# A change to a kernel

A Trainium2 kernel in Tile for eight cores. Each change is traced through the code before it is run; then its result is given, and at the end why.

## The inputs

From the reference program:

~~~python
D_MODEL = 2048
BATCH = 1
SEQ = 512
DEPTH = 1
CTX_LEN = 256
GRID_W = 64
N_MIXERS = 2
N_HEADS = 16
HEAD_DIM = D_MODEL // N_HEADS
WIN_ROWS = 8
WIN_COLS = 16
Q_COLS = 16
K_COLS = Q_COLS + WIN_COLS
POOL_WINDOWS = (2, 4, 8, 16)
N_POOL_GROUPS = len(POOL_WINDOWS)
POOL_GROUP = D_MODEL // N_POOL_GROUPS
D_FF = -(-8 * D_MODEL // (3 * 256)) * 256
N_ADA = 6
LN_EPS = 1e-5
DN_ALPHA = (2 * DEPTH) ** 0.25
DN_BETA = (8 * DEPTH) ** -0.25
N_NA_LAYERS = len([i for i in range(DEPTH) if i % N_MIXERS == 0])
N_POOL_LAYERS = DEPTH - N_NA_LAYERS
kernel_name = "hybrid_natten_pool_deepnorm_dit"
_drawn_inputs = setup_float32
def setup_float32(seed: int = 0) -> dict:
    key = jax.random.key(0)
    ks = jax.random.split(key, 20)
    f32 = jnp.float32
    def nrm(k, shape, s):
        return jax.random.normal(k, shape, f32) * s
    v_scale = jnp.concatenate([jnp.ones((2 * D_MODEL,), f32), jnp.full((D_MODEL,), DN_BETA, f32)])
    return {
        "x": nrm(ks[0], (BATCH, SEQ, D_MODEL), 1.0),
        "c": nrm(ks[1], (BATCH, D_MODEL), 1.0),
        "ctx": nrm(ks[2], (BATCH, CTX_LEN, D_MODEL), 1.0),
        "c_ctx": nrm(ks[3], (D_MODEL,), 1.0),
        "ada_w": nrm(ks[4], (DEPTH, D_MODEL, N_ADA * D_MODEL), 0.5 * D_MODEL ** -0.5),
        "ada_b": nrm(ks[5], (DEPTH, N_ADA * D_MODEL), 0.02),
        "ln_mix_g": 1.0 + nrm(ks[6], (DEPTH, D_MODEL), 0.02),
        "ln_mix_b": nrm(ks[7], (DEPTH, D_MODEL), 0.02),
        "ln_ffn_g": 1.0 + nrm(ks[8], (DEPTH, D_MODEL), 0.02),
        "ln_ffn_b": nrm(ks[9], (DEPTH, D_MODEL), 0.02),
        "na_w_qkv": nrm(ks[10], (N_NA_LAYERS, D_MODEL, 3 * D_MODEL), D_MODEL ** -0.5) * v_scale,
        "na_w_o": nrm(ks[11], (N_NA_LAYERS, D_MODEL, D_MODEL), DN_BETA * D_MODEL ** -0.5),
        "na_rpb": nrm(ks[12], (N_NA_LAYERS, N_HEADS, 2 * WIN_ROWS - 1, 2 * WIN_COLS - 1), 0.1),
        "pool_w": nrm(ks[13], (N_POOL_LAYERS, N_POOL_GROUPS, POOL_GROUP, POOL_GROUP), DN_BETA * POOL_GROUP ** -0.5),
        "pool_scale": 1.0 + nrm(ks[14], (N_POOL_LAYERS, D_MODEL), 0.05),
        "ffn_w_in": nrm(ks[15], (DEPTH, D_MODEL, 2 * D_FF), D_MODEL ** -0.5),
        "ffn_w_out": nrm(ks[16], (DEPTH, D_FF, D_MODEL), DN_BETA * D_FF ** -0.5),
    }
def setup_float32(seed=0):
    import zlib
    import numpy as np
    out = dict(_drawn_inputs(seed))
    spreads = {}
    factors = {'ctx': 7.255,
     'c_ctx': 3.069,
     'ada_b': 6.55,
     'ln_mix_g': 2.779,
     'ln_mix_b': 2.808,
     'ln_ffn_g': 23.764,
     'ln_ffn_b': 22.959,
     'na_rpb': 200.0}
    for name, (base, spread) in spreads.items():
        noise = np.random.default_rng([zlib.crc32(name.encode()), seed]).standard_normal(out[name].shape)
        drawn = base * np.exp(spread * noise) if base else spread * noise
        out[name] = __import__('jax').numpy.asarray(drawn.astype(out[name].dtype))
    for name, factor in factors.items():
        out[name] = (out[name] * factor).astype(out[name].dtype)
    return out
def setup_inputs():
    return {k: jnp.asarray(v).astype(jnp.bfloat16) for k, v in setup_float32(0).items()}
~~~

## The kernel

This version passes the check below.

~~~python
from contextlib import ExitStack
import concourse.bass as bass
from concourse import mybir
AXES = ("core_a", "core_b", "hbm")
GROUPS = [list(range(8))]
BF = mybir.dt.bfloat16
F32 = mybir.dt.float32
ACTF = mybir.ActivationFunctionType
ALU = mybir.AluOpType
ENG = mybir.EngineType
AX = mybir.AxisListType
ALPHA = 2.0 ** 0.25
EPS = 1e-5
NEG = -1e30
D = 2048
KT = 16
FF = 704
NWARM = 3
def input_shard_spec():
    return {
        "ctx": (None, None, AXES),
        "na_rpb": (None, AXES, None, None),
        "na_w_o": (None, None, AXES),
        "ffn_w_out": (None, AXES, None),
    }
def kernel(tc, ins, outs):
    nc = tc.nc
    out = outs[0]
    with ExitStack() as st:
        pp = st.enter_context(tc.sbuf_pool(name="persist", bufs=1))
        ps = st.enter_context(tc.psum_pool(name="psum", bufs=1))
        dp = st.enter_context(tc.tile_pool(name="dram", bufs=1, space=bass.MemoryType.DRAM))
        est = ExitStack()
        ep = est.enter_context(tc.sbuf_pool(name="early", bufs=1))
        def bank(shape, dt=F32, name="bk"):
            return ps.tile(shape, dt, tag="b", bufs=6, name=name)
        def abank(shape, dt=F32, name="ab"):
            return ps.tile(shape, dt, tag="a", bufs=2, name=name)
        st.enter_context(tc.manual_schedule(engines={ENG.PE, ENG.SP, ENG.Activation, ENG.DVE}))
        pid = nc.sync.partition_id()
        trig = []
        def behind(ins_, op, reason, cls=mybir.DependencyClass.NoSync):
            tc.add_manual_dep(ins_, op.ins.name, mybir.DependencyInfo(cls, mybir.DependencyReason.DATA), reason=reason)
        def xchg(dst, src, stream, after=None, **kw):
            with tc.collective(replica_groups=GROUPS, shared_outs=[dst], sems=1, stream=stream) as cc_:
                if after is not None:
                    behind(cc_.barrier_signals[0], after, "ready signal behind an urgent send")
                (recv,) = cc_.sems
                inc = cc_.remote_dma_broadcast_einops(dst, src, remote_sem=recv, **kw)
                trig.append(cc_.last_trigger)
                cc_.wait_inc(recv, inc, acquire=[dst])
        def xchg_cut(pairs, stream, **kw):
            with tc.collective(replica_groups=GROUPS, shared_outs=[d for d, _ in pairs], sems=len(pairs),
                               stream=stream) as cc_:
                incs = [cc_.remote_dma_broadcast_einops(d, s, remote_sem=recv, **kw)
                        for (d, s), recv in zip(pairs, cc_.sems)]
                for (d, _), recv, inc in zip(pairs, cc_.sems, incs):
                    cc_.wait_inc(recv, inc, acquire=[d])
        onesf = pp.tile([128, 128], F32, name="onesf")
        ident = pp.tile([128, 128], BF, name="ident")
        rep16 = pp.tile([16, 128], BF, name="rep16")
        blkq = pp.tile([128, 128], F32, name="blkq")
        ones_row = pp.tile([1, 128], BF, name="ones_row")
        epsc = pp.tile([128, 3], F32, name="epsc")
        epsk = pp.tile([128, 3], F32, name="epsk")
        neghalf = pp.tile([128, 1], F32, name="neghalf")
        pad = pp.tile([16, 2, 64], BF, name="pad")
        rpb = pp.tile([16, 2, 31], BF, name="rpb")
        mk16 = pp.tile([16, 3, 32], BF, name="mk16")
        c_sb = pp.tile([128, 2, 16], BF, name="c_sb")
        cs = ep.tile([128, 2, 256], BF, name="cs")
        nc.scalar.dma_start(out=cs[:], in_=ins["ctx"][0].rearrange("(t p) d -> p t d", p=128))
        nc.scalar.dma_start(out=c_sb[:, 0, :], in_=ins["c"][0].rearrange("(p t) -> p t", t=16))
        nc.scalar.dma_start(out=c_sb[:, 1, :], in_=ins["c_ctx"].rearrange("(p t) -> p t", t=16))
        nc.gpsimd.memset(rpb[:], 0.0)
        nc.gpsimd.memset(pad[:], 0.0)
        nc.gpsimd.memset(ones_row[:], 1.0)
        nc.gpsimd.memset(onesf[:], 1.0)
        nc.gpsimd.affine_select(out=ident[:], in_=onesf[:], pattern=[[1, 128]], compare_op=ALU.is_equal,
                                fill=0.0, base=0, channel_multiplier=-1)
        nc.gpsimd.affine_select(out=rep16[:], in_=onesf[0:16, :], pattern=[[0, 8], [1, 16]], compare_op=ALU.is_equal,
                                fill=0.0, base=0, channel_multiplier=-1)
        nc.gpsimd.memset(blkq[:], 1.0 / D)
        nc.gpsimd.affine_select(out=blkq[:], in_=blkq[:], pattern=[[-8, 16], [0, 8]], compare_op=ALU.is_ge,
                                fill=0.0, base=0, channel_multiplier=1)
        nc.gpsimd.affine_select(out=blkq[:], in_=blkq[:], pattern=[[8, 16], [0, 8]], compare_op=ALU.is_ge,
                                fill=0.0, base=7, channel_multiplier=-1)
        nc.gpsimd.memset(neghalf[:], -0.5)
        nc.gpsimd.memset(epsc[:], 0.0)
        nc.gpsimd.memset(epsk[:], 0.0)
        nc.gpsimd.memset(epsk[:, 1:2], 256.0 * EPS)
        nc.gpsimd.memset(epsc[:, 1:2], EPS)
        nc.gpsimd.memset(mk16[:], 0.0)
        for s, j in ((0, 0), (1, 1), (2, 3)):
            m = mk16[:, s, :]
            if j == 1:
                nc.gpsimd.affine_select(out=m, in_=m, pattern=[[1, 32]], compare_op=ALU.is_ge, fill=NEG,
                                        base=0, channel_multiplier=-1)
                nc.gpsimd.affine_select(out=m, in_=m, pattern=[[-1, 32]], compare_op=ALU.is_ge, fill=NEG,
                                        base=15, channel_multiplier=1)
            elif j == 0:
                nc.gpsimd.affine_select(out=m, in_=m, pattern=[[1, 32]], compare_op=ALU.is_ge, fill=NEG,
                                        base=8, channel_multiplier=-1)
                nc.gpsimd.affine_select(out=m[:, 16:32], in_=m[:, 16:32], pattern=[[-1, 16]], compare_op=ALU.is_ge,
                                        fill=NEG, base=7 - 16, channel_multiplier=1)
            else:
                nc.gpsimd.affine_select(out=m[:, 0:16], in_=m[:, 0:16], pattern=[[1, 16]], compare_op=ALU.is_ge,
                                        fill=NEG, base=-8, channel_multiplier=-1)
                nc.gpsimd.affine_select(out=m, in_=m, pattern=[[-1, 32]], compare_op=ALU.is_ge, fill=NEG,
                                        base=23, channel_multiplier=1)
        nc.scalar.dma_start(out=rpb[1:16], in_=ins["na_rpb"][0].rearrange("h d x -> d h x"))
        nc.gpsimd.tensor_copy(pad[:, :, 17:48], rpb[:, :, ::-1])
        adaw = ins["ada_w"][0].rearrange("(p t) (s c) -> p t s c", t=16, s=6)
        adab = ins["ada_b"].rearrange("o (s c) -> o s c", s=6)
        cols = bass.ds(pid * 256, 256)
        ada1 = []
        def load_ada1(i):
            for s in range(2):
                t = ep.tile([128, 4, 256], BF, tag="ada", bufs=12, name="ada1")
                if i < 3:
                    nc.sync.dma_start(out=t[:], in_=adaw[:, 4 * i:4 * i + 4, s, cols])
                ada1.append(t)
            if i == 3:
                for u in range(2):
                    for s in range(2):
                        nc.sync.dma_start(out=ada1[6 + s][:, 2 * u:2 * u + 2],
                                          in_=adaw[:, 12 + 2 * u:14 + 2 * u, s, cols])
        xs = ep.tile([128, 4, 256], BF, name="xs")
        abrow = pp.tile([1, 2, 256], BF, name="abrow")
        accz = pp.tile([128, 4, 256], BF, name="accz")
        nc.gpsimd.memset(accz[:], 0.0)
        load_ada1(0)
        nc.sync.dma_start(out=xs[:], in_=ins["x"][0].rearrange("(t p) d -> p t d", p=128)[:, :, cols])
        load_ada1(1)
        load_ada1(2)
        nc.sync.dma_start(out=abrow[:], in_=adab[:, 0:2, cols])
        load_ada1(3)
        wq_d = ins["na_w_qkv"][0].rearrange("(k p) (s c) -> k p s c", p=128, s=3)
        wqkv = ep.tile([128, KT, 3, 256], BF, name="wqkv")
        KORD = [2 * R + i for i in range(2) for R in range(8)]
        wload = [nc.sync.dma_start(out=wqkv[:, kt], in_=wq_d[kt, :, :, cols]) for kt in KORD[:10]]
        scr = dp.tile([2, 16, 64], BF, name="scr")
        th = pp.tile([128, 2, 16], F32, name="th")
        nc.scalar.activation(th[:], c_sb[:], ACTF.Tanh, scale=0.5)
        nc.scalar.dma_start(out=scr[:].rearrange("h d x -> d h x"), in_=pad[:])
        bt = pp.tile([128, 2, 512], BF, name="bt")
        sap = scr[:]
        for h in range(2):
            nc.sync.dma_start(out=bt[:, h], in_=bass.AP(sap.tensor, sap.offset + 1024 * h + 49,
                                                        [[64, 8], [1, 16], [1, 512]]))
        for kt in KORD[10:]:
            nc.sync.dma_start(out=wqkv[:, kt], in_=wq_d[kt, :, :, cols])
        sc = pp.tile([128, 16, 2], BF, name="sc")
        s1 = pp.tile([128, 2, 16], F32, name="s1")
        nc.vector.scalar_tensor_tensor(s1[:], th[:], 1.0, c_sb[:], ALU.add, ALU.mult)
        nc.vector.tensor_scalar(sc[:].rearrange("p t v -> p v t"), s1[:], 0.5, None, ALU.mult)
        scf = pp.tile([128, 16], F32, name="scf")
        nc.vector.tensor_scalar(scf[:], s1[:, 0], 0.5, None, ALU.mult)
        onesb = pp.tile([128, 128], BF, name="onesb")
        nc.gpsimd.memset(onesb[:], 1.0)
        scz = pp.tile([128, 16, 32], BF, name="scz")
        nc.gpsimd.memset(scz[:], 0.0)
        nc.vector.tensor_copy(scz[:, :, 0:1], sc[:, :, 0:1])
        pm = abank([128, 2, 2, 2], name="pm")
        pts = [bank([128, 768], BF, name=f"pt{i}") for i in range(2)]
        first = True
        for t in range(16):
            for s in range(2):
                for i in range(2):
                    nc.tensor.matmul(pm[:, s, i], ada1[2 * (t // 4) + s][:, t % 4, i * 128:(i + 1) * 128], sc[:, t, :],
                                     start=first, stop=False, skip_group_check=True)
                    first = False
            if t == 7:
                for i in range(2):
                    for q in range(4):
                        nc.tensor.transpose(pts[i][:, q * 128:(q + 1) * 128], xs[:, q, i * 128:(i + 1) * 128],
                                            ident[:])
        for s in range(2):
            for i in range(2):
                nc.tensor.matmul(pm[:, s, i], abrow[:, s, i * 128:(i + 1) * 128], ones_row[:, 0:2],
                                 start=False, stop=True, skip_group_check=True)
        hx = [ep.tile([128, 8, 512], BF, name=f"hx{i}") for i in range(2)]
        hxcb = pp.tile([128, 2, 2048], BF, tag="hxc", bufs=1, name="hxcb")
        hxc = [hxcb[:, i].rearrange("p (R c) -> p R c", R=8) for i in range(2)]
        hm = [ep.tile([128, 512], BF, name=f"hm{i}") for i in range(2)]
        hc = [ep.tile([128, 256], BF, name=f"hc{i}") for i in range(2)]
        def x_copy(i, half):
            ho = hm[i][:].rearrange("p (o r c) -> p r o c", o=8, r=8)
            pi = pts[i][:, 0:512].rearrange("p (r o c) -> p r o c", r=8, o=8)
            o = slice(4 * half, 4 * half + 4)
            (nc.scalar.copy if half else nc.vector.tensor_copy)(ho[:, :, o], pi[:, :, o])
        def x_send(i):
            x_copy(i, 0)
            x_copy(i, 1)
            xchg(hx[i][:], hm[i][:], "j2" if i else "j0", repeat="R p f -> S p R f")
        x_copy(0, 0)
        x_copy(0, 1)
        xchg(hx[0][:, :, 0:256], hm[0][:, 0:256], "j0", repeat="R p f -> S p R f")
        mods = pp.tile([128, 8], F32, name="mods")
        mod = pp.tile([128, 8, 8], F32, name="mod")
        nc.scalar.copy(mods[:, 0:4], pm[:, 0].rearrange("p i v -> p (i v)"))
        mop = nc.vector.tensor_scalar(mods[:, 4:8], pm[:, 1].rearrange("p i v -> p (i v)"), 1.0, None, ALU.add)
        tc.add_manual_dep(wload[2].ins, mop.ins.name,
                          mybir.DependencyInfo(mybir.DependencyClass.Sync, mybir.DependencyReason.DATA),
                          reason="weights behind the parameter gather")
        xchg(mod[:], mods[:], "j2", repeat="R p f -> S p R f")
        xchg(hx[0][:, :, 256:512], hm[0][:, 256:512], "j3", repeat="R p f -> S p R f")
        behind(trig[-1].ins, trig[-2], "second token half behind the parameter gather")
        for i in range(2):
            for q in range(2):
                nc.tensor.transpose(pts[i][:, 512 + q * 128:640 + q * 128], cs[:, q, i * 128:(i + 1) * 128], ident[:])
        def warm(n, rhs=None):
            pw = abank([128, 512], name="pw")
            rhs = wo[:, 0:2].rearrange("p t f -> p (t f)") if rhs is None else rhs
            for _ in range(n):
                nc.tensor.matmul(pw[:], ident[:], rhs, start=True, stop=True)
        pmk = abank([128, 96], name="pmk")
        nc.tensor.matmul(pmk[:], rep16[:], mk16[:].rearrange("c s k -> c (s k)"), start=True, stop=True)
        mk = pp.tile([128, 3, 32], BF, name="mk")
        nc.vector.tensor_copy(mk[:].rearrange("p s k -> p (s k)"), pmk[:])
        warm(NWARM, xs[:, 0:2].rearrange("p t f -> p (t f)"))
        def c_send(i):
            (nc.scalar.copy if i else nc.vector.tensor_copy)(hc[i][:], pts[i][:, 512:768])
            xchg(hxc[i], hc[i][:], "j3" if i else "j1", repeat="R p f -> S p R f")
        lnb = pp.tile([128, 4, 256], BF, name="lnb")
        ada2 = []
        for t in range(16):
            a = ep.tile([128, 4, 256], BF, tag="ada", bufs=12, name="ada2")
            nc.sync.dma_start(out=a[:, 0:3], in_=adaw[:, t, 2:5, cols])
            ada2.append(a)
            if t == 3:
                nc.sync.dma_start(out=accz[0:1], in_=adab[:, 2:6, cols])
            if t == 7:
                for i, n in enumerate(("ln_mix_g", "ln_mix_b", "ln_ffn_g", "ln_ffn_b")):
                    src = ins[n][0]
                    nc.sync.dma_start(out=lnb[:, i], in_=bass.AP(src.tensor, src.offset, [[0, 16], [256, 8], [1, 256]]))
        wo = pp.tile([128, KT, 256], BF, name="wo")
        for i in range(8):
            nc.sync.dma_start(out=wo[:, 2 * i:2 * i + 2],
                              in_=ins["na_w_o"][0].rearrange("(k p) c -> p k c", p=128)[:, 2 * i:2 * i + 2])
        xres = pp.tile([128, 4, 256], BF, name="xres")
        nc.sync.dma_start(out=xres[:], in_=ins["x"][0][bass.ds(pid * 64, 64), :].rearrange(
            "(j a) (q f) -> (a q) j f", j=4, q=8))
        win = pp.tile([128, KT, 2 * FF], BF, name="win")
        win_d = ins["ffn_w_in"][0].rearrange("(k p) (s c) -> k p s c", p=128, s=2)
        win_p = win_d.rearrange("k p s c -> p k s c")
        winl, gates = [], []
        for u in range(2):
            kt = 0
            while kt < KT:
                w = 2 if (u == 0 and kt < 12) or (u == 1 and kt >= 8) else 1
                k2 = slice(kt, kt + w)
                if u == 0 and kt in (4, 8):
                    gates.append(len(winl))
                winl.append(nc.sync.dma_start(out=win[:, k2, 352 * u:352 * u + 352],
                                              in_=win_p[:, k2, 0, bass.ds(pid * FF + 352 * u, 352)]))
                nc.sync.dma_start(out=win[:, k2, FF + 64 + 320 * u:FF + 384 + 320 * u],
                                  in_=win_p[:, k2, 1, bass.ds(pid * FF + 320 * u, 320)])
                kt += w
        for kt in range(0, KT, 4):
            nc.sync.dma_start(out=win[:, kt:kt + 4, FF:FF + 64], in_=win_d.rearrange("k p s c -> p k s c")[
                :, kt:kt + 4, 1, bass.ds(pid * FF + 640, 64)])
        pk = [bank([128, 512], name=f"pk{h}") for h in range(2)]
        pv = [bank([128, 2, 256], name=f"pv{g}") for g in range(2)]
        pkc = pvc = None
        def mods_of(kt, v):
            R, a = kt // 2, 2 * (kt % 2) + v
            return mod[:, R, a:a + 1], mod[:, R, 4 + a:5 + a]
        biast = pp.tile([128, 2, 3, 4, 64], BF, name="biast")
        def bias_tiles(after):
            OFF = (0, -8, -16)
            for h in range(2):
                btv = bt[:, h].rearrange("p (r x) -> p r x", x=64)
                for s in range(3):
                    for (slot, ok, n) in (((0, 0, 4),) if s != 1 else ((0, 3, 1), (1, 0, 3))):
                        x0 = 16 + OFF[s] + 8 * ok
                        for u in range(n):
                            op = nc.gpsimd.tensor_tensor(
                                out=biast[:, h, s, slot + u].rearrange("p (r c) -> p r c", c=8),
                                in0=btv[:, :, 63 - x0 - 8 * u:55 - x0 - 8 * u:-1],
                                in1=mk[:, s, 8 * (ok + u):8 * (ok + u) + 8].unsqueeze(1).to_broadcast([128, 8, 8]),
                                op=ALU.add)
                            for a_ in after:
                                tc.add_manual_dep(op.ins, a_.ins.name,
                                                  mybir.DependencyInfo(mybir.DependencyClass.NoSync,
                                                                       mybir.DependencyReason.DATA),
                                                  reason="bias tiles behind the gathers")
        NDV = 8
        acc = ep.tile([128, 768], F32, name="acc")
        accb = ep.tile([128, 768], BF, name="accb")
        def ada2_dve(t):
            w = ada2[t][:, 0:3].rearrange("p s c -> p (s c)")
            prev = acc[:] if t else accz[:, 0:3].rearrange("p s c -> p (s c)")
            nc.vector.scalar_tensor_tensor(acc[:], w, scf[:, t:t + 1], prev, ALU.mult, ALU.add)
        lna = pp.tile([128, 2, 256], F32, name="lna")
        kT = pp.tile([128, 2, 512], BF, name="kT")
        kcT = pp.tile([128, 2, 256], BF, name="kcT")
        V = pp.tile([128, 4, 256], BF, name="V")
        Vm = pp.tile([128, 2, 256], BF, name="Vm")
        Vc = pp.tile([128, 2, 256], BF, name="Vc")
        def k_main(n_, c0=0, c1=512):
            kt = KORD[n_]
            for h in range(2):
                nc.tensor.matmul(pk[h][:, c0:c1], wqkv[:, kt, 1, h * 128:(h + 1) * 128], hx[kt % 2][:, kt // 2, c0:c1],
                                 start=n_ == c0 == 0, stop=n_ == KT - 1, skip_group_check=True)
        def v_main(n_, gs=range(4)):
            kt = KORD[n_]
            for g in gs:
                nc.tensor.matmul(pv[g // 2][:, g % 2], hx[kt % 2][:, kt // 2, g * 128:(g + 1) * 128], wqkv[:, kt, 2],
                                 start=n_ == 0 and g % 2 == 0, stop=n_ == KT - 1, skip_group_check=True)
        def k_ctx(n_):
            kt = KORD[n_]
            for h in range(2):
                nc.tensor.matmul(pkc[:, h], wqkv[:, kt, 1, h * 128:(h + 1) * 128], hxc[kt % 2][:, kt // 2],
                                 start=n_ == 0 and h == 0, stop=n_ == KT - 1, skip_group_check=True)
        def v_ctx(n_):
            kt = KORD[n_]
            for g in range(2):
                nc.tensor.matmul(pvc[:, g], hxc[kt % 2][:, kt // 2, g * 128:(g + 1) * 128], wqkv[:, kt, 2],
                                 start=n_ == 0 and g == 0, stop=n_ == KT - 1, skip_group_check=True)
        def mod_x(n_, c0=0, c1=512):
            hx_k = hx[n_ // 8][:, n_ % 8, c0:c1]
            sh_, sc_ = mods_of(KORD[n_], 0)
            nc.vector.tensor_scalar(hx_k, hx_k, sc_, sh_, ALU.mult, ALU.add)
        def mod_c(n_):
            hc_k = hxc[n_ // 8][:, n_ % 8]
            sh_, sc_ = mods_of(KORD[n_], 1)
            nc.scalar.activation(hc_k, hc_k, ACTF.Identity, scale=sc_, bias=sh_)
        H0, H1 = range(8), range(8, 16)
        for n_ in H0:
            if n_ == 0:
                for c0 in (0, 256):
                    for m_ in (0, 1):
                        mod_x(m_, c0, c0 + 256)
                        k_main(m_, c0, c0 + 256)
                        v_main(m_, (c0 // 128, c0 // 128 + 1))
            elif n_ > 1:
                mod_x(n_)
                k_main(n_)
                v_main(n_)
            if n_ == 2:
                c_send(0)
            elif n_ == 3:
                x_send(1)
            elif n_ == 5:
                c_send(1)
                del pts[:]
                bias_tiles(trig[-2:])
        pkc = bank([128, 2, 256], name="pkc")
        pvc = bank([128, 2, 256], name="pvc")
        for n_ in H0:
            mod_c(n_)
            k_ctx(n_)
            v_ctx(n_)
        for n_ in H1:
            mod_x(n_)
        for n_ in H1:
            mod_c(n_)
        for t in range(5):
            ada2_dve(t)
        for n_ in H1:
            k_main(n_)
        for n_ in H1:
            k_ctx(n_)
        nc.scalar.copy(kT[:, 0], pk[0][:])
        nc.scalar.copy(kT[:, 1], pk[1][:])
        nc.scalar.copy(kcT[:], pkc[:])
        def v_done(g):
            (nc.vector.tensor_copy if g else nc.scalar.copy)(V[:, 2 * g:2 * g + 2], pv[g][:])
        def vm_copies():
            nc.gpsimd.tensor_copy(Vm[0:64, 0], V[0:64, 2])
            nc.gpsimd.tensor_copy(Vm[64:128, 0], V[64:128, 0])
            nc.gpsimd.tensor_copy(Vm[0:64, 1], V[0:64, 3])
            nc.gpsimd.tensor_copy(Vm[64:128, 1], V[64:128, 1])
        nc.scalar.mul(lna[:], lnb[:, 0:2], ALPHA)
        qT = pp.tile([128, 2, 512], BF, name="qT")
        SCL = 128.0 ** -0.5
        pqs = {}
        def q_unit(hf, h, u, part=slice(0, 4)):
            if u == 0:
                pqs[hf, h] = (bank if hf else abank)([128, 256], name="pq")
            pq = pqs[hf, h]
            for n_ in range(4 * u + part.start, 4 * u + part.stop):
                kt = KORD[n_]
                nc.tensor.matmul(pq[:], wqkv[:, kt, 0, h * 128:(h + 1) * 128],
                                 hx[kt % 2][:, kt // 2, hf * 256:(hf + 1) * 256], start=n_ == 0, stop=n_ == KT - 1)
            if u == 3 and not hf:
                q_ev(hf, h)
        def q_ev(hf, h):
            pq = pqs.pop((hf, h))
            for jj in range(2):
                j = 2 * hf + jj
                qo = qT[:, h, j * 128:(j + 1) * 128].rearrange("p (r o c) -> p o r c", r=8, o=2)
                qi = pq[:, jj * 128:(jj + 1) * 128].rearrange("p (o r c) -> p o r c", r=8, o=2)
                nc.scalar.mul(qo, qi[:, :, ::-1], SCL)
        def q_head(hf, h):
            for u in range(4):
                q_unit(hf, h, u)
        oTs = [pp.tile([128, 2, 128], BF, name=f"oTs{j}") for j in range(4)]
        ST = {}
        def bias_of(j, h):
            return biast[:, h, (0, 1, 1, 2)[j]].rearrange("p o x -> p (o x)")
        def att_s(j, h, post=True, bk=None):
            s = (bk or bank)([128, 512], name="sc_ps")
            qv = qT[:, h, j * 128:(j + 1) * 128]
            ko = kT[:, h].rearrange("p (o x) -> p o x", o=8)
            nc.tensor.matmul(s[:, 256:512], qv, kcT[:, h], start=True, stop=True)
            if j in (0, 3):
                o0 = 0 if j == 0 else 4
                nc.tensor.matmul(s[:, 0:256], qv, ko[:, o0:o0 + 4], start=True, stop=j > 1)
            else:
                o0 = 1 if j == 1 else 3
                nc.tensor.matmul(s[:, 0:64], qv, ko[:, o0 + 3], start=True, stop=False)
                nc.tensor.matmul(s[:, 64:256], qv, ko[:, o0:o0 + 3], start=False, stop=j > 1)
            if j < 2:
                nc.tensor.matmul(s[:, 0:256], ident[:], bias_of(j, h), start=False, stop=True)
            ST[j, h] = s
            if post:
                att_p(j, h)
        def att_p(j, h):
            s = ST[j, h]
            if j > 1:
                nc.vector.tensor_tensor(out=s[:, 0:256], in0=s[:, 0:256], in1=bias_of(j, h), op=ALU.add)
            nm = pp.tile([128, 1], F32, tag="nm", bufs=4, name="nm")
            nc.vector.tensor_reduce(nm[:], s[:], AX.X, ALU.max, negate=True)
            P = pp.tile([128, 512], BF, tag="P", bufs=4, name="P")
            rs = pp.tile([128, 1], F32, tag="rs", bufs=4, name="rs")
            nc.scalar.activation(P[:], s[:], ACTF.Exp, bias=nm[:], accum_out=rs[:])
            ST[j, h] = (P, rs)
        def att_n(j, h):
            P, rs = ST[j, h]
            ri = pp.tile([128, 1], F32, tag="ri", bufs=4, name="ri")
            nc.vector.reciprocal(ri[:], rs[:])
            nc.vector.tensor_scalar(P[:], P[:], ri[:], None, ALU.mult)
        def att_t(j, h, dve=False):
            P, rs = ST[j, h]
            pt = bank([128, 512], BF, name="ptp")
            for t in range(4):
                nc.tensor.transpose(pt[:, t * 128:(t + 1) * 128], P[:, t * 128:(t + 1) * 128], ident[:])
            PT = pp.tile([128, 512], BF, tag="PT", bufs=2, name="PT")
            (nc.vector.tensor_copy if dve else nc.scalar.copy)(PT[:], pt[:])
            ST[j, h] = PT
        def att_o(j, h):
            PT = ST.pop((j, h))
            hs = slice(h * 128, (h + 1) * 128)
            tl = [(V[:, 0, hs], V[:, 1, hs]), (Vm[:, 0, hs], V[:, 1, hs]), (Vm[:, 1, hs], V[:, 2, hs]),
                  (V[:, 2, hs], V[:, 3, hs])][j]
            po = bank([128, 128], name="po")
            vs = [tl[0], tl[1], Vc[:, 0, hs], Vc[:, 1, hs]]
            for t in range(4):
                nc.tensor.matmul(po[:], vs[t], PT[:, t * 128:(t + 1) * 128], start=t == 0, stop=t == 3)
            op = nc.vector.tensor_copy(oTs[j][:, h].rearrange("p (r x) -> p r x", r=8),
                                       po[:].rearrange("p (r x) -> p r x", r=8)[:, ::-1])
            if h == 1 and j == 0:
                behind(winl[gates[0]].ins, op, "weights behind the attention exchange", mybir.DependencyClass.Sync)
        psm = [None, None]
        def ada2_cols(i):
            w = (512, 256)[i]
            psm[i] = abank([128, w], name=f"a2c{i}")
            for t0 in (8, 12):
                for g in range(4):
                    wt = ada2[t0 + g][:, 0:3].rearrange("p s c -> p (s c)")[:, 512 * i:512 * i + w]
                    nc.tensor.matmul(psm[i][32 * g:32 * g + 32], scz[:, t0 + g], wt, start=t0 == 8, stop=t0 == 12)
        def ada2_sum(i):
            w = (512, 256)[i]
            nc.vector.tensor_tensor(accb[:, 512 * i:512 * i + w], psm[i][:], acc[:, 512 * i:512 * i + w], ALU.add)
        def ada2_end(i):
            w = (512, 256)[i]
            psm[i] = abank([128, w], name=f"a2{i}")
            nc.tensor.matmul(psm[i][:], onesb[:], accb[:, 512 * i:512 * i + w], start=True, stop=True)
        def g2_make():
            pc = abank([128, 256], name="g2c")
            for t0 in range(0, 16, 4):
                for g in range(4):
                    nc.tensor.matmul(pc[32 * g:32 * g + 32], scz[:, t0 + g], adag[:, t0 + g], start=t0 == 0,
                                     stop=t0 == 12)
            ag = lp.tile([128, 256], BF, name="ag")
            nc.vector.tensor_tensor(ag[:], pc[:], accz[:, 3], ALU.add)
            return ag
        def g2_end(ag):
            p2 = abank([128, 256], name="g2p")
            nc.tensor.matmul(p2[:], onesb[:], ag[:], start=True, stop=True)
            nc.scalar.copy(g2s[:], p2[:])
            g2_send()
        a2r = pp.tile([128, 2, 256], F32, name="a2r")
        g1r = pp.tile([128, 256], F32, name="g1r")
        g2r = pp.tile([128, 8, 256], BF, name="g2r")
        A2 = pp.tile([128, 256], F32, name="A2")
        B2 = pp.tile([128, 256], F32, name="B2")
        g2s = pp.tile([128, 256], BF, name="g2s")
        def g2_send():
            xchg(g2r[:], g2s[:], "j0", trig_h2, repeat="R p f -> S p R f")
        a2s = pp.tile([16, 2, 256], F32, name="a2s")
        def ada2_ev():
            nc.vector.tensor_copy(a2s[:, 0], psm[0][0:16, 256:512])
            nc.vector.tensor_scalar(a2s[:, 1], psm[1][0:16, 0:256], 1.0, None, ALU.add)
        def ada2_send():
            xchg(a2r[:], a2s[:], "j2", repeat="R a s f -> S (a R) s f")
        def ln_mods(i):
            if i == 0:
                nc.vector.tensor_tensor(A2[:], lnb[:, 0], a2r[:, 1], ALU.mult)
                nc.vector.tensor_tensor(B2[:], lnb[:, 1], a2r[:, 1], ALU.mult)
            else:
                nc.vector.tensor_tensor(B2[:], B2[:], a2r[:, 0], ALU.add)
        oTr, ysd = {}, {}
        yrec = [pp.tile([128, 2, 256], BF, name=f"yr{i}") for i in range(2)]
        def gather_o(j):
            oTr[j] = pp.tile([128, 8, 256], BF, tag="oTr", bufs=2, name="oTr")
            xchg(oTr[j][:], oTs[j][:].rearrange("p h t -> p (h t)"), f"j{j}", trig_h2 if j > 1 else None,
                 repeat="R p f -> S p R f")
        pys = {}
        YST = ("j3", "j0", "j2", "j3")
        HST = ("j1", "j2", "j2", "j3")
        def wo_mm(j, k0=0, k1=KT):
            py = pys.get(j) or bank([128, 256], name="py")
            for k in range(k0, k1):
                nc.tensor.matmul(py[:], oTr[j][:, k // 2, (k % 2) * 128:(k % 2 + 1) * 128], wo[:, k], start=k == 0,
                                 stop=k == KT - 1)
            pys[j] = py
        def wo_ev(j):
            py = pys.pop(j)
            ysd[j] = pp.tile([128, 256], BF, tag="ysd", bufs=2, name="ysd")
            op = nc.vector.tensor_tensor(ysd[j][:], py[:], g1r[:], ALU.mult)
            if j == 0:
                behind(winl[gates[1]].ins, op, "weights behind the first partial sums", mybir.DependencyClass.Sync)
            xchg(yrec[j // 2][:, j % 2], ysd[j][:], YST[j], trig_h2 if j > 1 else None, rearrange="R (S a) f -> S (a R) f")
        A = [(0, 0), (0, 1), (1, 0), (1, 1)]
        B = [(2, 0), (2, 1), (3, 0), (3, 1)]
        q_head(0, 0)
        q_head(0, 1)
        for jh in A:
            att_s(*jh, post=False, bk=abank if jh == A[3] else None)
        for jh in A[:3]:
            att_p(*jh)
        att_n(*A[0])
        att_p(*A[3])
        att_n(*A[1])
        for n_ in H1:
            v_main(n_, (0, 1))
        v_done(0)
        for n_ in range(8, 12):
            v_ctx(n_)
        ada2_dve(5)
        att_t(*A[0])
        att_n(*A[2])
        att_n(*A[3])
        for n_ in range(12, 16):
            v_ctx(n_)
        nc.scalar.copy(Vc[:], pvc[:])
        ada2_dve(6)
        att_t(*A[1], dve=True)
        for n_ in range(8, 10):
            v_main(n_, (2, 3))
        att_o(*A[0])
        att_o(*A[1])
        gather_o(0)
        ada2_dve(7)
        for n_ in range(10, 16):
            v_main(n_, (2, 3))
        v_done(1)
        vm_copies()
        att_t(*A[2])
        ada2_cols(0)
        ada2_sum(0)
        att_t(*A[3])
        ada2_cols(1)
        ada2_sum(1)
        att_o(*A[2])
        att_o(*A[3])
        gather_o(1)
        ada2_end(0)
        ada2_end(1)
        nc.scalar.copy(g1r[:], psm[0][:, 0:256])
        ada2_ev()
        wo_mm(0)
        wo_ev(0)
        ada2_send()
        q_unit(1, 0, 0)
        LN = {}
        def ln_in(key, y_ap, res, alpha, part=0, parts=1, sq_dve=False):
            if part == 0:
                stt = pp.tile([128, parts, 3], F32, tag=f"lns{parts}", bufs=2, name="lns")
                t = pp.tile([128, 256], F32, tag="lnt", bufs=2, name="lnt")
                LN[key] = (t, stt)
            t, stt = LN[key][0:2]
            w = 256 // parts
            cs_ = slice(part * w, (part + 1) * w)
            sq = pp.tile([128, w], BF, tag=f"lnq{w}", bufs=1, name="lnq")
            nc.vector.scalar_tensor_tensor(t[:, cs_], res[:, cs_], alpha, y_ap, ALU.mult, ALU.add,
                                           accum_out=stt[:, part, 0:1])
            if sq_dve:
                if parts == 2:
                    nc.scalar.mul(stt[:, part, 2:3], stt[:, part, 0:1], -1.0)
                nc.vector.scalar_tensor_tensor(sq[:], t[:, cs_], 1.0, t[:, cs_], ALU.mult, ALU.mult,
                                               accum_out=stt[:, part, 1:2])
            else:
                nc.scalar.activation(sq[:], t[:, cs_], ACTF.Square, accum_out=stt[:, part, 1:2])
        def ln_stat(key):
            t, stt = LN[key]
            parts = stt.shape[1]
            pst = abank([128, 2], name="pst")
            for i in range(parts):
                nc.tensor.matmul(pst[:], blkq[:], stt[:, i, 0:2], start=i == 0, stop=i == parts - 1)
            mv = pp.tile([128, 2], F32, tag="lnm", bufs=2, name="lnm")
            nc.vector.scalar_tensor_tensor(mv[:], pst[:], 1.0, epsc[:, 0:2], ALU.mult, ALU.add)
            ve = pp.tile([128, 1], F32, tag="lnve", bufs=2, name="lnve")
            nc.vector.scalar_tensor_tensor(ve[:], mv[:, 0:1], mv[:, 0:1], mv[:, 1:2], ALU.mult, ALU.subtract,
                                           reverse1=True)
            rstd = pp.tile([128, 1], F32, tag="lnr", bufs=2, name="lnr")
            nc.gpsimd.tensor_tensor(out=rstd[:], in0=ve[:], in1=neghalf[:], op=ALU.pow)
            LN[key] = (t, mv, rstd)
        def ln_stat_fast(key, part):
            t, stt = LN[key][0:2]
            if part == 0:
                LN[key] = (t, stt, abank([128, 3], name="pst"))
            pst = LN[key][2]
            if part == 0:
                nc.tensor.matmul(pst[:], blkq[:], epsk[:], start=True, stop=False)
            nc.tensor.matmul(pst[:], blkq[:], stt[:, part], start=False, stop=part == 1)
            if part == 1:
                ve = pp.tile([128, 1], F32, tag="lnve", bufs=2, name="lnve")
                nc.vector.tensor_scalar(out=ve[:], in0=pst[:, 0:1], scalar1=pst[:, 2:3], scalar2=pst[:, 1:2],
                                        op0=ALU.mult, op1=ALU.add)
                rstd = pp.tile([128, 1], F32, tag="lnr", bufs=2, name="lnr")
                nc.gpsimd.tensor_tensor(out=rstd[:], in0=ve[:], in1=neghalf[:], op=ALU.pow)
                LN[key] = (t, pst, rstd)
        def ln_u(key, g):
            t, mv, rstd = LN[key]
            u = pp.tile([128, 256], F32, tag="lnu", bufs=2, name="lnu")
            nc.vector.scalar_tensor_tensor(u[:], t[:], mv[:, 0:1], g, ALU.subtract, ALU.mult)
            return u
        def ln_out(key, dst, g, b, u=None):
            rstd = LN[key][2]
            u = ln_u(key, g) if u is None else u
            return nc.vector.scalar_tensor_tensor(dst, u[:], rstd[:], b, ALU.mult, ALU.add)
        h2b = {}
        h2r = [pp.tile([128, 2, 8, 2, 8, 16], BF, tag="hxc", bufs=1, name="h2r0"), None]
        def ln1_a(j):
            hf, jj = j // 2, j % 2
            ln_in(("m", j), yrec[hf][:, jj], xres[:, j], ALPHA, sq_dve=j == 0)
        def ln1_b(j):
            ln_stat(("m", j))
        us = {}
        def ln1_u(j):
            us[j] = ln_u(("m", j), A2[:])
        def ln1_c(j):
            h2b[j] = pp.tile([128, 1, 256], BF, tag="h2b", bufs=2, name="h2b")
            ln_out(("m", j), h2b[j][:, 0], A2[:], B2[:], us.pop(j, None))
        def ln1_d(j):
            hf, jj = j // 2, j % 2
            pt = abank([128, 2, 128], BF, name="pth")
            for i in range(2):
                nc.tensor.transpose(pt[:, i], h2b[j][:, 0, i * 128:(i + 1) * 128], ident[:])
            hs = pp.tile([128, 2, 8, 16], BF, tag="hs", bufs=2, name="hs")
            nc.scalar.copy(hs[:].rearrange("p i q a -> p i a q"), pt[:].rearrange("p i (a q) -> p i a q", q=8))
            xchg(h2r[hf][:, jj].rearrange("p R i q a -> p R (i q a)"), hs[:].rearrange("p i q a -> p (i q a)"),
                 HST[j], trig_h2 if j > 1 else trig[-1], repeat="R p f -> S p R f")
        def ln1_e(j):
            hf, jj = j // 2, j % 2
            ln_out(("m", j), x1a[hf][:, jj], lna[:, 0], lna[:, 1])
        ln1_a(0)
        ln_mods(0)
        wo_mm(1)
        ln1_b(0)
        ln1_u(0)
        wo_ev(1)
        ln_mods(1)
        q_unit(1, 0, 1)
        q_unit(1, 0, 2)
        q_unit(1, 0, 3)
        q_ev(1, 0)
        q_unit(1, 1, 0)
        q_unit(1, 1, 1, slice(0, 2))
        ln1_c(0)
        ln1_d(0)
        q_unit(1, 1, 1, slice(2, 4))
        ln1_a(1)
        q_unit(1, 1, 2)
        q_unit(1, 1, 3)
        ln1_b(1)
        ln1_u(1)
        ln1_c(1)
        q_ev(1, 1)
        est.close()
        for k in (0, 2, 1, 3):
            att_s(*B[k], post=False)
        lp = st.enter_context(tc.sbuf_pool(name="late", bufs=1, reuse_waits="tile"))
        wout = lp.tile([128, 5, D], BF, name="wout")
        wout5 = lp.tile([128, D // 2], BF, name="wout5")
        adag = lp.tile([128, 16, 256], BF, name="adag")
        for t0 in range(0, 16, 4):
            nc.sync.dma_start(out=adag[:, t0:t0 + 4], in_=adaw[:, t0:t0 + 4, 5, cols])
        wout_d = ins["ffn_w_out"][0]
        for m in range(5):
            for s in range(4):
                nc.sync.dma_start(out=wout[:, m, s * 512:(s + 1) * 512],
                                  in_=wout_d[m * 128:m * 128 + 128, s * 512:(s + 1) * 512])
        for s in range(2):
            nc.sync.dma_start(out=wout5[64 * s:64 * s + 64, :], in_=wout_d[640:FF, 1024 * s:1024 * s + 1024])
        x1a = [lp.tile([128, 2, 256], F32, name=f"x1{i}") for i in range(2)]
        h2r[1] = lp.tile([128, 2, 8, 2, 8, 16], BF, name="h2r1")
        aT = [lp.tile([128, 6, 2, 8, 16], BF, name=f"aT{i}") for i in range(2)]
        pgs = {}
        def ffn_mm(hf, m, t0, tn, ss=range(2)):
            if (hf, m) not in pgs:
                pgs[hf, m] = bank([128, 2, 256], name="pg")
            pg = pgs[hf, m]
            for s in ss if m < 5 else (0,):
                c0 = ((0, FF + 64)[s] + m * 128) if m < 5 else 640
                for kt in range(KT):
                    nc.tensor.matmul(pg[:, s, 128 * t0:128 * (t0 + tn)], win[:, kt, c0:c0 + 128],
                                     h2r[hf][:, t0:t0 + tn, :, kt % 2, kt // 2], start=kt == 0, stop=kt == KT - 1)
        def ffn_act(hf, m):
            pg = pgs.pop((hf, m))
            sg = lp.tile([128, 256], F32, tag="sg", bufs=2, name="sg")
            r0 = 0 if m < 5 else 64
            nc.scalar.activation(sg[r0:128], pg[0:128 - r0, 0], ACTF.Silu)
            for h in (slice(0, 128),) if m < 5 else (slice(64, 128), slice(0, 64)):
                nc.vector.tensor_tensor(aT[hf][h, m].rearrange("p j R a -> p (j R a)"), sg[r0:128],
                                        pg[:, 1] if m < 5 else pg[64:128, 0], ALU.mult)
        def ffn_in(hf, m):
            ffn_mm(hf, m, 0, 2)
            ffn_act(hf, m)
        y2r, fins = {}, {}
        pos_ = []
        def half_tile(hf, jj, pos, rhs, qs=None):
            for i in range(2):
                r = slice(64 * i, 64 * i + 64)
                if pos[i] is not None:
                    nc.tensor.matmul(pos[i], aT[hf][r, 5, jj].rearrange("p R a -> p (R a)"),
                                     rhs[r, qs[i]] if qs else rhs[r], start=True, stop=False)
        def full_tiles(hf, jj, po, rhs):
            for m in range(5):
                nc.tensor.matmul(po, aT[hf][:, m, jj].rearrange("p R a -> p (R a)"), rhs(m), start=False, stop=m == 4)
        def ffn_out(j, half):
            hf, jj = j // 2, j % 2
            if half == 0:
                y2s[j] = lp.tile([128, 8, 256], BF, tag="y2", bufs=2, name="y2")
            y2 = y2s[j]
            if half == 0:
                pos_[:] = [[bank([128, 512], name="po2") for _ in range(2)] for _ in range(2)]
                for k in range(2):
                    half_tile(hf, jj, [p[:] for p in pos_[k]], wout5[:, 512 * k:512 * k + 512])
            pos = pos_[half]
            for i in range(2):
                c0 = 1024 * i + 512 * half
                full_tiles(hf, jj, pos[i][:], lambda m: wout[:, m, c0:c0 + 512])
                nc.vector.tensor_tensor(y2[:].rearrange("p q f -> p (q f)")[:, c0:c0 + 512], pos[i][:],
                                        g2r[:].rearrange("p q f -> p (q f)")[:, c0:c0 + 512], ALU.mult)
            if half:
                y2r[j] = lp.tile([128, 8, 256], BF, tag="rc", bufs=2, name="rc")
                xchg(y2r[j][:], y2[:], f"j{j}", trig_h2, rearrange="R (S a) q f -> S (a q) R f")
        def ffn_out_c(j, fh, qg):
            hf, jj = j // 2, j % 2
            if fh == qg == 0:
                y2s[j] = lp.tile([128, 2, 8, 128], BF, tag="y2", bufs=2, name="y2")
                y2r[j] = lp.tile([128, 2, 8, 128], BF, tag="rc", bufs=2, name="rc")
                w5 = wout5[:].rearrange("p (q f) -> p q f", q=4)
                del pos_[:]
                for k in range(2):
                    f5 = slice(128 * k, 128 * k + 128)
                    pos_.append([bank([128, 4, 128], name="po2") for _ in range(2)])
                    if (j, k) == (3, 1):
                        pos_[1][1:] = [(pos_[1][1][:, 0:2], bank([128, 2, 128], name="po2")[:])]
                        half_tile(hf, jj, [pos_[1][0][:], pos_[1][1][0]], w5[:, :, f5], (slice(0, 4), slice(0, 2)))
                        half_tile(hf, jj, [None, pos_[1][1][1]], w5[:, :, f5], (None, slice(2, 4)))
                    else:
                        half_tile(hf, jj, [p[:] for p in pos_[k]], w5[:, :, f5])
            fs = slice(128 * fh, 128 * fh + 128)
            po = pos_[fh][qg]
            for i, p in enumerate(po if isinstance(po, tuple) else (po[:],)):
                w = p.shape[1]
                q_ = slice(4 * qg + i * w, 4 * qg + i * w + w)
                full_tiles(hf, jj, p, lambda m: wout[:, m].rearrange("p (q f) -> p q f", q=8)[:, q_, fs])
                nc.vector.tensor_tensor(y2s[j][:, fh, q_], p, g2r[:, q_, fs], ALU.mult)
            if qg and (j, fh) == (3, 1):
                xchg_cut([(y2r[j][:, fh, :, c:c + 64], y2s[j][:, fh, :, c:c + 64]) for c in (0, 64)], RS[j, fh],
                         rearrange="R (S a) q f -> S (a q) R f")
            elif qg:
                xchg(y2r[j][:, fh], y2s[j][:, fh], RS[j, fh], rearrange="R (S a) q f -> S (a q) R f")
        y2s = {}
        RS = {(2, 0): "j3", (2, 1): "j2", (3, 0): "j1", (3, 1): "j3"}
        oview = out[0].rearrange("(R j a) (q f) -> j (a q) R f", R=8, j=4, q=8)
        def fin_a(j):
            hf, jj = j // 2, j % 2
            pr = lp.tile([128, 256], F32, tag="prs", bufs=1, name="prs")
            nc.vector.tensor_reduce(pr[:], y2r[j][:].rearrange("p R f -> p f R"), AX.X, ALU.add)
            ln_in(("f", j), pr[:], x1a[hf][:, jj], 1.0)
        def fin_c(j, fh, on_pe):
            hf, jj = j // 2, j % 2
            if on_pe:
                pr = bank([128, 128], name="pr")
                for c in (0, 64):
                    for R in range(8):
                        nc.tensor.matmul(pr[:, c:c + 64], ident[:], y2r[j][:, fh, R, c:c + 64], start=R == 0, stop=R == 7)
            else:
                pr = lp.tile([128, 128], F32, tag="prs", bufs=1, name="prc")
                nc.vector.tensor_reduce(pr[:], y2r[j][:, fh].rearrange("p R f -> p f R"), AX.X, ALU.add)
            ln_in(("f", j), pr[:], x1a[hf][:, jj], 1.0, fh, 2, on_pe)
        def fin_b(j, streams, stat=True):
            if stat:
                ln_stat(("f", j))
            ob = lp.tile([128, 256], BF, tag="ob", bufs=2, name="ob")
            obop = ln_out(("f", j), ob[:], lnb[:, 2], lnb[:, 3])
            fin = lp.tile([128, 8, 256], BF, tag="fin", bufs=2, name="fin")
            n = 128 // len(streams)
            fins[j] = [obop]
            if j >= 2:
                cut = [(fin[p:p + 32], ob[p:p + 32]) for p in range(0, 128, 32)]
                for i, st_ in enumerate(streams):
                    xchg_cut(cut[2 * i:2 * i + 2], st_, repeat="R p f -> S p R f")
            for i, st_ in enumerate(streams if j < 2 else ()):
                xchg(fin[i * n:i * n + n], ob[i * n:i * n + n], st_, repeat="R p f -> S p R f")
                if j < 2:
                    fins[j].append(nc.sync.dma_start(out=oview[j], in_=fin[:]))
            if j >= 2:
                for p in range(0, 128, 32):
                    fins[j].append(nc.sync.dma_start(out=oview[j][p:p + 32], in_=fin[p:p + 32]))
        ffn_mm(0, 0, 0, 1, (0,))
        ln1_d(1)
        trig_h2 = trig[-1]
        att_p(*B[0])
        att_p(*B[1])
        att_n(*B[0])
        att_p(*B[2])
        att_n(*B[1])
        att_p(*B[3])
        att_n(*B[2])
        ffn_mm(0, 0, 0, 1, (1,))
        ffn_mm(0, 1, 0, 1)
        att_n(*B[3])
        ffn_mm(0, 0, 1, 1)
        ffn_act(0, 0)
        att_t(*B[0])
        att_t(*B[1])
        ffn_mm(0, 1, 1, 1)
        ffn_act(0, 1)
        att_o(*B[0])
        att_o(*B[1])
        gather_o(2)
        att_t(*B[2])
        att_t(*B[3])
        ffn_in(0, 2)
        att_o(*B[2])
        att_o(*B[3])
        gather_o(3)
        ln1_e(0)
        ln1_e(1)
        ffn_in(0, 3)
        for j in (2, 3):
            wo_mm(j)
            wo_ev(j)
        ln1_a(2)
        ag = g2_make()
        ffn_in(0, 5)
        ln1_b(2)
        ln1_c(2)
        ln1_a(3)
        g2_end(ag)
        ffn_in(0, 4)
        ffn_out(0, 0)
        ln1_d(2)
        ln1_b(3)
        ln1_c(3)
        ffn_out(0, 1)
        ln1_d(3)
        ln1_e(2)
        ln1_e(3)
        ffn_out(1, 0)
        ffn_out(1, 1)
        ffn_in(1, 0)
        ffn_in(1, 1)
        fin_a(0)
        ffn_in(1, 2)
        fin_b(0, ("j0",))
        fin_a(1)
        ffn_in(1, 3)
        ffn_in(1, 5)
        fin_b(1, ("j1",))
        ffn_in(1, 4)
        for fh in range(2):
            for qg in range(2):
                ffn_out_c(2, fh, qg)
        fin_c(2, 0, False)
        ffn_out_c(3, 0, 0)
        pr21 = lp.tile([128, 128], F32, tag="prs2", bufs=1, name="pr21")
        def red21(i):
            c = slice(64 * i, 64 * i + 64)
            nc.vector.tensor_reduce(pr21[:, c], y2r[2][:, 1, :, c].rearrange("p R f -> p f R"), AX.X, ALU.add)
        red21(0)
        ffn_out_c(3, 0, 1)
        red21(1)
        ln_in(("f", 2), pr21[:], x1a[1][:, 0], 1.0, 1, 2)
        ffn_out_c(3, 1, 0)
        ffn_out_c(3, 1, 1)
        ln_stat(("f", 2))
        fin_b(2, ("j0", "j2"), False)
        fin_c(3, 0, True)
        fin_c(3, 1, True)
        ln_stat_fast(("f", 3), 0)
        ln_stat_fast(("f", 3), 1)
        fin_b(3, ("j1", "j3"), False)
        behind(fins[2][4].ins, fins[3][0], "store behind the last gathers", mybir.DependencyClass.Sync)
~~~

## The check

Each version is built for the chip and then run in the instruction-level simulator with its race detector on. The run must end, and the outputs must be finite and agree with the reference within bounds. A version can fail by a data race, a semaphore race, a deadlock, NaN or inf, wrong values, a read of memory that it has not written, or a refusal by the build. The simulator fills memory that was never written with NaN and refuses most reads of bytes that still belong to an earlier tile. Tile gives a tile its slot at its first write; tiles of one tag take their slots in the order in which the code first writes them, while other ready work may be reordered; a deadlock over slots is found when the kernel is built.

## Change 1, to the kernel above

~~~diff
--- before.py
+++ after.py
@@ -759,27 +759,31 @@
                 del pos_[:]
                 for k in range(2):
                     f5 = slice(128 * k, 128 * k + 128)
-                    pos_.append([bank([128, 4, 128], name="po2") for _ in range(2)])
                     if (j, k) == (3, 1):
-                        pos_[1][1:] = [(pos_[1][1][:, 0:2], bank([128, 2, 128], name="po2")[:])]
-                        half_tile(hf, jj, [pos_[1][0][:], pos_[1][1][0]], w5[:, :, f5], (slice(0, 4), slice(0, 2)))
-                        half_tile(hf, jj, [None, pos_[1][1][1]], w5[:, :, f5], (None, slice(2, 4)))
+                        f0, f1 = (slice(128 + c, 192 + c) for c in (0, 64))
+                        b0 = bank([128, 8, 64], name="po2")
+                        b1 = [bank([128, 4, 64], name="po2") for _ in range(2)]
+                        for lo, flo, hi, fhi in ((b0[:, 0:4], f0, b1[1][:], f1), (b1[0][:], f1, b0[:, 4:8], f0)):
+                            half_tile(hf, jj, [lo, None], w5[:, :, flo])
+                            half_tile(hf, jj, [None, hi], w5[:, :, fhi])
+                        pos_.append([((b0[:], slice(0, 8), f0),),
+                                     tuple((b1[i][:], slice(4 * i, 4 * i + 4), f1) for i in range(2))])
                     else:
-                        half_tile(hf, jj, [p[:] for p in pos_[k]], w5[:, :, f5])
-            fs = slice(128 * fh, 128 * fh + 128)
-            po = pos_[fh][qg]
-            for i, p in enumerate(po if isinstance(po, tuple) else (po[:],)):
-                w = p.shape[1]
-                q_ = slice(4 * qg + i * w, 4 * qg + i * w + w)
+                        ps_ = [bank([128, 4, 128], name="po2") for _ in range(2)]
+                        half_tile(hf, jj, [p[:] for p in ps_], w5[:, :, f5])
+                        pos_.append([((ps_[i][:], slice(4 * i, 4 * i + 4), f5),) for i in range(2)])
+            for p, q_, fs in pos_[fh][qg]:
                 full_tiles(hf, jj, p, lambda m: wout[:, m].rearrange("p (q f) -> p q f", q=8)[:, q_, fs])
-                nc.vector.tensor_tensor(y2s[j][:, fh, q_], p, g2r[:, q_, fs], ALU.mult)
-            if qg and (j, fh) == (3, 1):
-                xchg_cut([(y2r[j][:, fh, :, c:c + 64], y2s[j][:, fh, :, c:c + 64]) for c in (0, 64)], RS[j, fh],
-                         rearrange="R (S a) q f -> S (a q) R f")
+                nc.vector.tensor_tensor(y2s[j][:, fh, q_, fs.start - 128 * fh:fs.stop - 128 * fh], p, g2r[:, q_, fs],
+                                        ALU.mult)
+            if (j, fh) == (3, 1):
+                c = slice(64 * qg, 64 * qg + 64)
+                xchg(y2r[j][:, fh, :, c], y2s[j][:, fh, :, c], ("j0", "j3")[qg],
+                     rearrange="R (S a) q f -> S (a q) R f")
             elif qg:
                 xchg(y2r[j][:, fh], y2s[j][:, fh], RS[j, fh], rearrange="R (S a) q f -> S (a q) R f")
         y2s = {}
-        RS = {(2, 0): "j3", (2, 1): "j2", (3, 0): "j1", (3, 1): "j3"}
+        RS = {(2, 0): "j3", (2, 1): "j2", (3, 0): "j1"}
         oview = out[0].rearrange("(R j a) (q f) -> j (a q) R f", R=8, j=4, q=8)
         def fin_a(j):
             hf, jj = j // 2, j % 2
@@ -894,7 +898,7 @@
         ffn_out_c(3, 1, 0)
         ffn_out_c(3, 1, 1)
         ln_stat(("f", 2))
-        fin_b(2, ("j0", "j2"), False)
+        fin_b(2, ("j2", "j0"), False)
         fin_c(3, 0, True)
         fin_c(3, 1, True)
         ln_stat_fast(("f", 3), 0)
~~~

### Trace

1. The hunks, in order.
 - Setup in `ffn_out_c`: for `(j, k) == (3, 1)` the three "po2" tiles become `b0` [128, 8, 64] F32 and two `b1` [128, 4, 64] F32, all tag "b" (6 slots), with four `half_tile` matmuls in a new order. Every other case builds `ps_` and stores triples `(tile, q slice, f slice)` in `pos_`.
 - Drain loop: `for p, q_, fs in pos_[fh][qg]` replaces the derived slices; the multiply writes `y2s[j][:, fh, q_, fs.start - 128 * fh:...]`.
 - Sends: for (3, 1) each `qg` sends one 64-feature half by `xchg`, on "j0" then "j3"; the `xchg_cut` goes, and so does the `RS` entry (3, 1).
 - `fin_b(2, ("j2", "j0"), False)` swaps two streams.

2. Ordinary cases, j=2 and (3, k=0). `f5` is 0:128 for k=0 and 128:256 for k=1. `ps_[0]` carries q 0:4 and `ps_[1]` carries q 4:8, which are the values of the old `q_` with w=4. The stored `fs` is `f5`, equal to the old `slice(128*fh, ...)` when `fh` equals k. The destination slice is `fs.start - 128*fh` = 0 to 128, the whole last axis. The lambda reads `q_` and `fs` during the same trip that sets them. The name `ps_` does not hide the pool `ps`. Unchanged in effect.

3. Shapes for (3, 1). `f0` is 128:192 and `f1` is 192:256. `b0` has 8*64 = 512 F32 = 2048 bytes, exactly one bank; each `b1` has 1024 bytes and takes a bank of its own. The count for j=3 is 2 + 1 + 2 = 5 slots, against the former 2 + 2 + 1 = 5, so tag "b" has no greater need. `w5[:, :, flo]` is [128, 4, 64]; `half_tile` takes rows 0:64 for i=0 (columns 0 to 1023 of `ffn_w_out`, q 0:4) and rows 64:128 for i=1 (q 4:8). The outputs are [128, 4, 64], 256 columns. All agree.

4. Which q goes where? Trip 1: `lo = b0[:, 0:4]` with `f0`, rows 0:64, gives q 0:4, f 128:192. `hi = b1[1][:]` with `f1`, rows 64:128, gives q 4:8, f 192:256. Trip 2: `lo = b1[0][:]` with `f1` gives q 0:4; `hi = b0[:, 4:8]` with `f0` gives q 4:8. The drain triples are `(b0, 0:8, f0)`, `(b1[0], 0:4, f1)` and `(b1[1], 4:8, f1)`. The mapping is right.

5. What do the start flags do? `half_tile` issues every matmul with `start=True, stop=False`. The sequence by bank is:
 - `b0[:, 0:4]`, start: clears the bits of bank b0, writes columns 0:256 and sets their bits.
 - `b1[1]`, start: another bank.
 - `b1[0]`, start: another bank.
 - `b0[:, 4:8]`, start: same bank as the first.
 M is 128 (`p R a` gives 8*16 columns of stationary), so every output covers all four quadrants. The Trainium skill's PSUM page states that a `first_mm` matmul clears the written-bits over the whole 2 KiB bank on the quadrants it writes, not just its own columns, and leaves the data. After the fourth matmul columns 0:256 of b0 still hold their partial sum, but their bits are clear; only columns 256:512 have bits set.

6. Does a later line cope with this? `full_tiles` runs `start=False` for m = 0 to 4 with `p = b0[:]`, 512 columns. At m=0, columns 256:512 have bits set and accumulate; columns 0:256 have bits clear and are overwritten. Trips m=1 to 4 then accumulate over all. So q 0:4, f 128:192 end with the sum over tiles 0 to 4 only; the contribution of `aT[1][0:64, 5, 1]` through `wout5[0:64]` is lost. No line between adds it again. A second `half_tile` into a bank of its own, as for `b1`, is unharmed.

7. Is the clear really bank-wide in the machine as this kernel is checked? `v_main` uses `start=n_ == 0 and g % 2 == 0`, so group g=1 of `pv[...]` first writes with start=False and relies on g=0's clear reaching its columns. `att_s` does the same with `s[:, 64:256]`, after `s[:, 256:512]`. Slots of tag "b" are reused, so without a bank-wide clear the matmul into `s[:, 64:256]` would add stale sums. The rule of step 5 is therefore one on which the printed lines depend.
 Those lines also show `skip_group_check=True` on several interleaved groups, and `half_tile` does not pass it. Whether that check objects to the second open start in b0 is not visible in the printed lines; the written-bit result does not need it.

8. Size of the error. 64 of this core's 704 FFN rows are missing, and every core runs the same code, so 512 of 5632 rows drop from the full sum: 1/11 of the terms, about 30% of the typical magnitude of that FFN output. It reaches token block j=3, q 0:4, 64 of each 256 features, which is 1/4 * 1/2 * 1/4 = 1/32 of the output elements. The gate scales the sum before it is added to `x1a`, and the result passes a layer norm with gain about 23.8. The FFN term is a sizeable part of the residual, so the damage is many times bf16 rounding. It is finite: no unwritten bytes are read, since every column of b0 is written by some matmul.

9. Row tiles. `b0[:, 0:4]` runs on rows 0:64 and `b0[:, 4:8]` on rows 64:128, two row tiles into one bank, which the skill says must not access it at the same time. Between them stands `b1[0]` on rows 0:64, behind the first in the same rows, and matmuls start and complete in program order. The interleaving separates the two by a whole 256-column matmul; no overlap is certain.

10. Sends and readers. With fh=1, qg=0 the multiply fills `y2s[3][:, 1, 0:8, 0:64]`, and `xchg` sends exactly c = 0:64. With qg=1 two multiplies fill f 64:128 for q 0:4 and 4:8, then c = 64:128 is sent. Each `xchg` takes its own semaphore and acquires its own `dst`. `fin_c(3, 1, True)` reads `y2r[3][:, 1, R, c:c+64]` for c = 0, 64, both received. The missing `RS` key is not looked up, since the (3, 1) branch comes before `elif qg`. All sends follow the multiplies that write their sources.

11. Streams. "j0" carries the early (3, 1) half and later the second pair of `fin_b(2)`; "j3" carries the late half and later the second pair of `fin_b(3)`. The order is the same on all eight cores, as the code has no branch on the core. `fins[2][4]` still exists: the list is `obop` plus four stores. No cycle appears.

12. Weighing. Addresses, slots, sends and readers close. One fault stands on every schedule: the second `start=True` in bank b0 clears the bits of q 0:4, and the first full tile overwrites their half-tile sum. A check on groups is possible but unseen. The forecast is finite wrong values.

Verdict before the run: it gives wrong values (chance of passing: 5 in 100).

### Result

The version failed with a data race.

~~~text
concourse.bass_interp.WorkerRaceCondition: Worker process crashed during simulation: 1 (exit code 1), 2 (exit code 1), 3 (exit code 1), 4 (exit code 1), 5 (exit code 1), 6 (exit code 1), 7 (exit code 1), 8 (exit code 1)
Worker 1 raised bass_rust.PsumBankConflict: PSUM bank conflict (core 0): PE WRITE(po2_1977) and the earlier PE WRITE(po2_1977) both use PSUM bank 6, partitions 0-31, and nothing orders them: the earlier instruction is PE instruction #2002 and engine PE is only synchronized with PE instructions through #1986. PSUM collision: two Tensor Engine matmuls from different row tiles (stationary operands at SBUF partitions 0 and 64, tiling mode 64x128) write the same PSUM bank quadrant (partitions 0-127 and 0-127) without ordering. The PE array runs different row tiles of one tiling mode concurrently; o [cut]
Prior Instruction I-1980 :  PE Matmult wait:S[DVE_88]>=149 out=[dt.float32@po2_1977_set:[[512, 128], [1, 256]]] in=[dt.bfloat16@wout5_1054_set+128:[[1024, 64], [256, 4], [1, 64]], dt.bfloat16@aT1_1086_set+1408:[[1536, 64], [1, 128]]] start_tensor_calc=True stop_tensor_calc=False tile_size=(64, 128) tile_position=(0, 0) ldweights=False  layer=timed_kernel
Current Instruction I-1983 :  PE Matmult out=[dt.float32@po2_1977_set+256:[[512, 128], [1, 256]]] in=[dt.bfloat16@wout5_1054_set+65664:[[1024, 64], [256, 4], [1, 64]], dt.bfloat16@aT1_1086_set+99712:[[1536, 64], [1, 128]]] start_tensor_calc=True stop_tensor_calc=False tile_size=(64, 128) tile_position=(64, 0) ldweights=False  layer=timed_kernel
Prior Instruction Traceback:
File "kernel.py", line 889, in kernel
ffn_out_c(3, 0, 0)
File "kernel.py", line 767, in ffn_out_c
half_tile(hf, jj, [lo, None], w5[:, :, flo])
File "kernel.py", line 730, in half_tile
nc.tensor.matmul(pos[i], aT[hf][r, 5, jj].re
~~~

## Trying a fix

The message, cut after "one tiling mode concurrently; o", names two matmuls into `po2_1977` in bank 6: I-1980 from partitions 0:64 at column 0, and I-1983 from 64:128 at +256. They are the first and fourth `half_tile` matmuls for `b0[:, 0:4]` and `b0[:, 4:8]`. Step 9 saw both row tiles but took program order and the matmul between them as enough. Neither is a wait: the earlier write is PE #2002, and PE is synchronized only through #1986. `b0 = bank([128, 8, 64], name="po2")` set this off. Behind it stands the lost sum of steps 5 and 6, since both matmuls start in one bank. A repair can give each row tile its own bank; that cures both. No other printed bank takes two row tiles of one tiling mode.

~~~diff
--- before.py
+++ after.py
@@ -762,11 +762,9 @@
                     if (j, k) == (3, 1):
                         f0, f1 = (slice(128 + c, 192 + c) for c in (0, 64))
-                        b0 = bank([128, 8, 64], name="po2")
-                        b1 = [bank([128, 4, 64], name="po2") for _ in range(2)]
-                        for lo, flo, hi, fhi in ((b0[:, 0:4], f0, b1[1][:], f1), (b1[0][:], f1, b0[:, 4:8], f0)):
-                            half_tile(hf, jj, [lo, None], w5[:, :, flo])
-                            half_tile(hf, jj, [None, hi], w5[:, :, fhi])
-                        pos_.append([((b0[:], slice(0, 8), f0),),
-                                     tuple((b1[i][:], slice(4 * i, 4 * i + 4), f1) for i in range(2))])
+                        b0, b1 = ([bank([128, 4, 64], name="po2") for _ in range(2)] for _ in range(2))
+                        for b_, f_ in ((b0, f0), (b1, f1)):
+                            half_tile(hf, jj, [p[:] for p in b_], w5[:, :, f_])
+                            pos_.append([]) if b_ is b0 else None
+                            pos_[1].append(tuple((b_[i][:], slice(4 * i, 4 * i + 4), f_) for i in range(2)))
                     else:
                         ps_ = [bank([128, 4, 128], name="po2") for _ in range(2)]
~~~

Each of the four half-tile matmuls now starts in its own bank, so no two row tiles of one tiling mode meet in one and no start clears another's bits. Block j=3 holds 2 + 4 = 6 "po2" tiles, exactly the six slots of tag "b". The j=2 tiles are drained by earlier multiplies, and `fin_c` asks for its bank after these drains, so no slot cycle appears. What remains is the unseen risk in the new split sends on "j0" and "j3". Chance of passing: 85 in 100.

The patched version passed the check.

The run confirms the repair: six "po2" tiles fit tag "b", no row-tile conflict is reported, and values are within bounds; it was not run on a chip. The patch cures the fault and keeps the two 64-feature sends. For the race alone, a wait or an explicit drain between the two row tiles would order them, though the second start would still clear the first one's bits. It gives up one spare slot and the single multiply over all eight q of `b0`, now two. The sends on "j0" and "j3" and the swap in `fin_b(2, ...)` passed together, none tested alone.

## Why change 1 failed

The deciding rule is in the message and in the Trainium skill's PSUM page: different row tiles of one tiling mode run concurrently, and software has to keep their writes to one bank apart. Disjoint columns do not help. Before the change no bank of this block took half tiles from both row tiles; `bank([128, 2, 128], name="po2")` was a further bank for rows 64:128.

A chip may be harmed: the skill measured error 1004 for such writes at four or more fp32 columns. Whether the two matmuls between prevent the overlap there was not run.

The trace in hindsight. Step 9 went wrong. It found the exact pair and rule, then closed them with "The interleaving separates the two by a whole 256-column matmul; no overlap is certain". The skill's TensorE page shows row tiles starting about 4 ns apart, so program order on PE alone does not keep row tiles apart, and the matmuls between are not a wait on the earlier write. The rule already cited was enough to forecast the race.

Step 12 therefore ranked wrong values first, although the detector stops at the unordered write. The lost partial sum of steps 5 and 6 follows from the skill's zero-region rule but was never shown by a run; the patched version lacks it, since each half tile has its own bank. Step 7 also blurs `att_s`: the clear serving `s[:, 64:256]` comes last from `s[:, 0:64]`. The 1/32 of step 8 counts the elements of the FFN sum; the layer norm's mean and variance would carry a smaller change into every feature of the same tokens.

To carry over. When matmuls of one tiling mode with stationary operands at different start partitions write the same partition quadrants of one PSUM bank, check that something orders the row tiles. Disjoint columns and other matmuls issued between them are not such an order.
